# A change to a kernel

A Trainium2 kernel in raw Bass. Each change is traced through the code before it is run; then its result is given, and at the end why.

## The inputs

From the reference program:

~~~python
D_MODEL = 2048
BATCH = 1
SEQ = 1024
DEPTH = 1
CHUNK = 64
EPS = 1e-6
S5_WIDTH = D_MODEL // 2
S5_GROUP = 16
S5_GROUPS = S5_WIDTH // S5_GROUP
S5_STATE = 64
S5_DT_MIN = 1e-3
S5_DT_MAX = 1e-1
RET_HEADS = 8
RET_WIDTH = D_MODEL // 2
RET_V_HEAD = RET_WIDTH // RET_HEADS
RET_QK_HEAD = RET_V_HEAD // 2
RET_QK = RET_HEADS * RET_QK_HEAD
ROPE_BASE = 10000.0
COL_SIZES = (S5_WIDTH, S5_WIDTH, RET_QK, RET_QK, RET_WIDTH, RET_WIDTH, D_MODEL, D_MODEL)
IN_COLS = 2 * S5_WIDTH + 2 * RET_QK + 2 * RET_WIDTH + 2 * D_MODEL
SPLIT_IDX = (S5_WIDTH,
             2 * S5_WIDTH,
             2 * S5_WIDTH + RET_QK,
             2 * S5_WIDTH + 2 * RET_QK,
             2 * S5_WIDTH + 2 * RET_QK + RET_WIDTH,
             2 * S5_WIDTH + 2 * RET_QK + 2 * RET_WIDTH,
             2 * S5_WIDTH + 2 * RET_QK + 2 * RET_WIDTH + D_MODEL)
kernel_name = "hybrid_s5_retention_gated_block"
_drawn_inputs = setup_inputs
def setup_inputs(seed: int = 0) -> dict:
    key = jax.random.key(seed)
    ks = jax.random.split(key, 20)
    f32 = jnp.float32
    nrm = lambda k, s: jax.random.normal(k, s, f32)
    x = nrm(ks[0], (BATCH, SEQ, D_MODEL))
    norm_pre = 1.0 + 0.01 * nrm(ks[1], (DEPTH, D_MODEL))
    w_in = nrm(ks[2], (DEPTH, D_MODEL, IN_COLS)) * D_MODEL ** -0.5
    lam_re = -0.5 + 0.01 * nrm(ks[3], (DEPTH, S5_GROUPS, S5_STATE))
    lam_im = (math.pi * jnp.arange(S5_STATE, dtype=f32))[None, None, :] + 0.01 * nrm(ks[4], (DEPTH, S5_GROUPS, S5_STATE))
    log_step = jax.random.uniform(ks[5], (DEPTH, S5_GROUPS), f32, math.log(S5_DT_MIN), math.log(S5_DT_MAX))
    s5_b_re = nrm(ks[6], (DEPTH, S5_GROUPS, S5_STATE, S5_GROUP)) * (2 * S5_GROUP) ** -0.5
    s5_b_im = nrm(ks[7], (DEPTH, S5_GROUPS, S5_STATE, S5_GROUP)) * (2 * S5_GROUP) ** -0.5
    s5_c_re = nrm(ks[8], (DEPTH, S5_GROUPS, S5_GROUP, S5_STATE)) * (2 * S5_STATE) ** -0.5
    s5_c_im = nrm(ks[9], (DEPTH, S5_GROUPS, S5_GROUP, S5_STATE)) * (2 * S5_STATE) ** -0.5
    s5_d = nrm(ks[10], (DEPTH, S5_WIDTH))
    w_glu = nrm(ks[11], (DEPTH, S5_WIDTH, S5_WIDTH)) * S5_WIDTH ** -0.5
    b_glu = 0.01 * nrm(ks[12], (DEPTH, S5_WIDTH))
    w_proj_s5 = nrm(ks[13], (DEPTH, S5_WIDTH, D_MODEL)) * S5_WIDTH ** -0.5
    w_proj_ret = nrm(ks[14], (DEPTH, RET_WIDTH, D_MODEL)) * RET_WIDTH ** -0.5
    w_out = nrm(ks[15], (DEPTH, D_MODEL, D_MODEL)) * D_MODEL ** -0.5
    norm_post = 1.0 + 0.01 * nrm(ks[16], (DEPTH, D_MODEL))
    return {"x": x, "norm_pre": norm_pre, "w_in": w_in, "lam_re": lam_re, "lam_im": lam_im,
            "log_step": log_step, "s5_b_re": s5_b_re, "s5_b_im": s5_b_im, "s5_c_re": s5_c_re,
            "s5_c_im": s5_c_im, "s5_d": s5_d, "w_glu": w_glu, "b_glu": b_glu,
            "w_proj_s5": w_proj_s5, "w_proj_ret": w_proj_ret, "w_out": w_out, "norm_post": norm_post}
def setup_inputs(seed=0):
    import zlib
    import numpy as np
    out = dict(_drawn_inputs(seed))
    spreads = {}
    factors = {'norm_pre': 10.707,
     'lam_re': 64.0,
     'lam_im': 17.397,
     'log_step': 18.164,
     's5_b_re': 34.561,
     's5_b_im': 33.483,
     's5_c_re': 34.828,
     's5_c_im': 35.524,
     'b_glu': 28.37,
     'norm_post': 46.858}
    for name, (base, spread) in spreads.items():
        noise = np.random.default_rng([zlib.crc32(name.encode()), seed]).standard_normal(out[name].shape)
        drawn = base * np.exp(spread * noise) if base else spread * noise
        out[name] = __import__('jax').numpy.asarray(drawn.astype(out[name].dtype))
    for name, factor in factors.items():
        out[name] = (out[name] * factor).astype(out[name].dtype)
    return out
~~~

## The kernel

This version passes the check below. Parts that the changes do not touch are left out, as marked.

~~~python
import math
from contextlib import ExitStack
import numpy as np
import concourse.bass as bass
from concourse import mybir
F32 = mybir.dt.float32
F32R = mybir.dt.float32r
I32 = mybir.dt.int32
ALU = mybir.AluOpType
ACT = mybir.ActivationFunctionType
AX_X = mybir.AxisListType.X
P = 128
D_MODEL = 2048
SEQ = 1024
# ... lines 15 to 17 left out
GROUP = 16
GROUPS = S5_WIDTH // GROUP
HEADS = 8
V_HEAD = S5_WIDTH // HEADS
QK_HEAD = V_HEAD // 2
ROPE_BASE = 10000.0
HALF = SEQ // 2
COLS = 512
STEP = 8
CHUNKS = SEQ // STEP
# ... lines 28 to 33 stand in the diff
TILES = (8, 8, 8, 8, 8, 8, 8, 4, 8, 8, 4, 4, 4, 4, 8, 8)
BASE = tuple(7 * sum(TILES[:g]) for g in range(len(TILES) + 1))
# ... lines 36 to 38 left out
GU, GV, GZR, GZS, GGS0, GQK, GGS1, GGLU, GGR0, GGR1, GWS0, GWS1, GWR0, GWR1, GO0, GO1 = range(16)
ROWS_OUT = (GV, GO0, GO1)
ORDER = tuple((0, 5, 1, 2, 3, 4, 6) if g == GU else tuple(range(7)) for g in range(len(TILES)))
OP_BASE = {GU: 0, GO0: 56, GGLU: 112, GWS0: 140, GWR0: 168}
A21_RET = 196
OPS = 200
RING = 3
ROWS_OF = (slice(0, 4), slice(4, 6), slice(6, 8))
# ... lines 47 to 54 stand in the diff
    g = max(i for i in range(len(TILES)) if BASE[i] <= s)
    slot, k = divmod(s - BASE[g], TILES[g])
# ... lines 57 to 90 left out
def dve_before(g):
    return sum(len(dve_takes(i)) for i in range(g))
def dve_count(g, p):
    return dve_before(g) + dve_takes(g).index(p) + 1
# ... lines 95 to 98 left out
GATE_STEP = {BASE[GWS0 + n // 4] + GATE_AT[GWS0 + n // 4][n % 4]: n for n in range(16)}
ADD_STEP = {BASE[GWS0 + n // 4] + ADD_AT[GWS0 + n // 4][n % 4]: n for n in range(16)}
def loads_until(g, k):
# ... lines 102 to 108 stand in the diff
        def sem(name):
            return ctx.enter_context(nc.semaphore(name))
        bx = sb("bx", [P, 8, COLS])
        by = sb("by", [P, 8, COLS])
# ... lines 113 to 120 left out
        eye_sb = sb("eye_sb", [P, P])
# ... lines 122 to 137 left out
        psum = ctx.enter_context(nc.psum_tensor("psum", [P, 8, COLS], F32))
        def area(a, n):
            return work[:, a:a + n]
# ... lines 141 to 143 left out
        (lam_r, lam_i, step_sb, par_re, par_im, d_sb, s0, s1, s2, s3, s4, s5, s6, s7, s8, s9) = [
# ... lines 145 to 168 stand in the diff
        g_step = [keep[:, 1 - n // 2, 1024 * (n % 2):1024 * (n % 2) + 1024] for n in range(4)]
        g_t = area(0, 8192).rearrange("p (j t c) -> p j t c", j=8, t=STEP)
# ... lines 171 to 212 left out
        powers_ready = sem("powers_ready")
# ... lines 214 to 224 left out
        act_evac, dve_evac, half_evac = sem("act_evac"), sem("dve_evac"), sem("half_evac")
        shaped = sem("shaped")
# ... lines 227 to 240 stand in the diff
        shifted_act, shifted_dve = sem("shifted_act"), sem("shifted_dve")
# ... lines 242 to 300 left out
        def side_banks(g):
            a = 4 - 4 * (g % 2)
            return psum[:, a:a + 4, :]
        def product_banks(g, p):
# ... lines 305 to 312 stand in the diff
            return state[:, 1:CHUNKS + 1, r, 4 * j:4 * j + 4].rearrange("p c k -> p k c")
        def permuted(g):
            return g in (GU, GZS)
# ... lines 316 to 326 left out
        def op_block(first, n=4):
# ... lines 328 to 333 left out
        def _(sp):
# ... lines 335 to 425 left out
            def load_mats(n):
                if n in (3, 4):
                    sp.wait_ge(summed, sums_before(GQK, 6, 4 * (n - 3) + 3) + 1)
                if n >= 4:
                    sp.wait_ge(y_mat_loaded[n % 4], 32)
                if n >= 5:
# ... lines 432 to 441 stand in the diff
                sp.dma_start(in_mats[:, j % 6, :], m2d[j]).then_inc(mat_loaded[j % 4], 16)
            def load_zs(n):
# ... lines 444 to 446 left out
                sp.dma_start(zs_ring[:, n % 2, :].rearrange("p (k m) -> p k m", k=4),
                             spill[1, i, 4 * c:4 * c + 4].rearrange("k p m -> p k m")).then_inc(zs_loaded[n % 2], 16)
# ... lines 449 to 483 left out
            for s in range(STEPS):
# ... lines 485 to 531 left out
                    load_b22(g, k)
# ... lines 533 to 564 stand in the diff
                    sp.wait_ge(kept_stored[2], store_until(GQK, 2))
                if g == GQK and at in (36, 44, 52, 53, 55):
# ... lines 567 to 574 left out
                if g == GGS1 and 6 <= at < 14:
                    sp.dma_start(g_t[:, at - 6], turned[8 + at - 6].rearrange("(t q c) -> q t c", t=STEP, q=P)).then_inc(g_loaded, 16)
# ... lines 577 to 639 left out
        def _(pool):
# ... lines 641 to 644 left out
            def then(ins):
                steps[0] += 1
                ins.then_inc(power_step, 1)
                pool.wait_ge(power_step, steps[0])
            def ts(dst, src, a, op, b=None, op2=ALU.bypass):
                if b is None:
                    then(pool.tensor_scalar(dst, src, a, None, op))
                else:
                    then(pool.tensor_scalar(dst, src, a, b, op, op2))
            def tt(dst, a, b, op):
                then(pool.tensor_tensor(dst, a, b, op))
# ... lines 656 to 750 left out
            pool.tensor_copy(s9, s8).then_inc(powers_ready, 1)
            for p in (A11, S4, S3, A12, A22):
                pool.wait_ge(op_stored[p], 32)
            pool.wait_ge(split, 2 * BASE[GV])
# ... lines 755 to 772 stand in the diff
                pool.dma_start(op_block(OP_BASE[GGLU] + 4 * op), src.rearrange("p (k m) -> p k m", k=4)).then_inc(glu_ops_stored, 16)
# ... lines 774 to 810 left out
        def _(act):
# ... lines 812 to 977 left out
            def scale_row(n, half):
                act.wait_ge(rows_normed, 2)
# ... lines 980 to 1011 stand in the diff
# ... lines 1012 to 1014 left out
                for par in range(2 if j < 2 else 1):
                    src = state[64 * par:64 * par + 64, 0:CHUNKS, 1, 4 * j:4 * j + 4].rearrange("p c k -> p k c")
                    A.activation(sc_ring[64:128, j % 2, par::2, :], src, ACT.Copy).then_inc(shifted_act, 1)
            def take_y():
                act.wait_ge(kept_stored[1], store_until(GQK, 1))
# ... lines 1020 to 1032 left out
            def retain():
                act.wait_ge(kept_stored[1], store_until(GGR0, 1))
                act.wait_ge(kept_stored[2], store_until(GGR0, 2))
                for n in range(BLOCKS):
# ... lines 1037 to 1054 left out
                    for a in range(4):
                        last = A.activation(o_n[:, 0, a, :], o_n[:, 0, a, :], ACT.Copy, scale=o_rstd[:, n % 2, a:a + 1])
                    last.then_inc(o_scaled_act, 1)
            ROW_AT = (8, 9, 11, 12, 17, 18, 19, 20)
            for s in range(STEPS + TAIL):
# ... lines 1060 to 1071 stand in the diff
                    take_first()
# ... lines 1073 to 1100 left out
                if BASE[GV] + 5 <= s < BASE[GV] + 13 and (s - BASE[GV] - 5) % 2 == 0:
                    store(GU, 6, [(s - BASE[GV] - 5) // 2])
                over = ended(s - 10)
                if over and 3 <= over[1] < 6 and over[0] == GQK:
# ... lines 1105 to 1112 stand in the diff
                    shift(1)
                if s == BASE[GO1] + 36:
# ... lines 1115 to 1127 left out
        def _(dve):
            V = nc.vector
            steps = [0]
            def then(ins):
                steps[0] += 1
                ins.then_inc(setup_step, 1)
                dve.wait_ge(setup_step, steps[0])
            def ts(dst, src, a, op, b=None, op2=ALU.bypass):
                if b is None:
                    then(V.tensor_scalar(dst, src, a, None, op))
                else:
# ... lines 1139 to 1164 stand in the diff
                return a.unsqueeze(2).broadcast_to([P, GROUPS, GROUP])
            def inputs_scaled(n):
                if n == 0:
                    dve.wait_ge(params_loaded, 4 * 16)
# ... lines 1169 to 1215 stand in the diff
                        dve.wait_ge(m3_ready, part)
                    tt(m3_tmp, coefs(cc_q), pows(pow_im), ALU.mult)
                else:
                    V.tensor_tensor(stage, stage, m3_tmp, ALU.subtract).then_inc(m3_ready, 1)
            then(V.memset(eps_sb[:, :], EPS))
            dve.wait_ge(gain_loaded, 16)
            def invert(i):
                n = 1 - i
                dve.wait_ge(std_ready, 2 * n + 1)
                V.reciprocal(x_rstd[:, i, :], x_rstd[:, i, :]).then_inc(rstd_ready, 1)
# ... lines 1226 to 1301 left out
            def sum_m_tile(k):
                dve.wait_ge(gated, 14 if k >= 4 else 16)
                V.tensor_tensor(s_out(k // 4)[:, COLS * (k % 4):COLS * (k % 4) + COLS], m_t[:, 1, k, :], m_t[:, 1, 8 + k, :],
                                ALU.add).then_inc(s_ready, 1)
            def sum_m(p, n):
# ... lines 1307 to 1309 left out
                if p == S2:
                    dve.wait_ge(s_kept[n], 48)
                    V.tensor_tensor(s_n, s_n, m_t[:, 0, ks, :], ALU.subtract).then_inc(s_ready, 1)
                elif p == S4:
                    dve.wait_ge(s_kept[n], 64)
                    V.tensor_tensor(s_n, m_t[:, 0, k2, :], s_n, ALU.subtract).then_inc(s_ready, 1)
# ... lines 1316 to 1334 stand in the diff
                                  ).then_inc(state_in_dve, 1)
# ... lines 1336 to 1550 left out
            for s in range(STEPS + TAIL):
# ... lines 1552 to 1563 left out
                if s < STEPS and TILES[g] == 4 and p == 4:
# ... lines 1565 to 1572 stand in the diff
                    evacuate(GO1, 5)
# ... lines 1574 to 1576 left out
                    weights_summed(step_of(g, 6, k))
# ... lines 1578 to 1585 stand in the diff
                    take_states()
                if over == (GQK, 6):
# ... lines 1588 to 1642 left out
                if g == GO0:
# ... lines 1644 to 1648 left out
                        sum_m(S4, (at - 22) // 4)
# ... lines 1650 to 1678 stand in the diff
                    shift(s - BASE[GQK] - 54)
# ... lines 1680 to 1724 left out
        def _(pe):
# ... lines 1726 to 1733 left out
            def banks_free(g, p):
# ... lines 1735 to 1744 left out
                elif p == 1:
                    if g:
                        pe.wait_ge(act_evac, 4 * g)
# ... lines 1748 to 1751 left out
                elif p in (2, 3, 4):
                    pe.wait_ge(act_evac, 4 * g + p - 1)
                elif g == GU and p == 6:
                    pe.wait_ge(dve_evac, dve_count(g, 3))
                elif p in (5, 6) and g != GU:
# ... lines 1757 to 1765 stand in the diff
                if g == GZS and p == 1:
# ... lines 1767 to 1799 left out
            def multiply_last():
                for n in range(4):
                    cols = slice(P * n, P * n + P)
                    for s in (STEPS - 2, STEPS - 1):
                        r = s % RING
                        for part in range(3):
# ... lines 1806 to 1810 left out
                            b = b_lo if part == 2 else b_hi
# ... lines 1812 to 1834 stand in the diff
                for b in range(16):
# ... lines 1836 to 1838 left out
                    if b == 12:
                        pe.wait_ge(act_evac, 4 * GZS)
# ... lines 1841 to 1895 left out
            def retain():
                pe.wait_ge(cleared, 2)
                for n in range(BLOCKS):
# ... lines 1899 to 1914 left out
                    for a in range(4 if n else 0):
                        for par in range(2):
                            rows = slice(64 * par, 64 * par + 64)
                            last = T.matmul(psum[:, 4 + par, 128 * a:128 * a + 128], q_xi[rows, a, :], ret_state[rows, a, :],
                                            start=False, stop=(a == 3), skip_group_check=True)
                            if a == 3:
                                last.then_inc(o_full, 1)
                    if n + 1 < BLOCKS:
# ... lines 1923 to 1929 stand in the diff
                                last = T.matmul(psum[64 * par:64 * par + 64, 1, 128 * a:128 * a + 128],
                                                k_zeta[:, 64 * hd:64 * hd + 64],
                                                v_row[:, n, V_HEAD * hd:V_HEAD * hd + V_HEAD], start=True, stop=True)
                        last.then_inc(kv_full, 1)
                    if n + 2 < BLOCKS:
                        turn_k(n + 1)
# ... lines 1936 to 1943 stand in the diff
                    outputs()
                if s == BASE[GGR0] + 53:
                    pe.wait_ge(dve_evac, dve_before(GGR1))
# ... lines 1947 to 1971 left out
    gdec = np.repeat(np.exp(BLOCK * log_g).reshape(4, 2).T, QK_HEAD, axis=0)
# ... lines 1973 to 1977 left out
    both = np.stack([np.cos(angle.astype(np.float64)), np.sin(angle.astype(np.float64))], 1)
    both = np.tile(both, (P // half, 1, 1)).reshape(P, 2, 2, HALF).transpose(2, 0, 1, 3)
    return np.ascontiguousarray(both, dtype=np.float32)
def layouts(x, norm_pre, w_in, lam_re, lam_im, log_step, s5_b_re, s5_b_im, s5_c_re, s5_c_im,
# ... lines 1982 to 1986 left out
    at = np.cumsum([0, S5_WIDTH, S5_WIDTH, 512, 512, S5_WIDTH, S5_WIDTH, D_MODEL, D_MODEL])
    part = [w[:, a:b] for a, b in zip(at[:-1], at[1:])]
    turn = (P * np.arange(8)[:, None] + np.arange(P).reshape(8, GROUP).T.reshape(1, -1)).reshape(-1)
    rot = np.arange(512).reshape(HEADS, 2, QK_HEAD // 2).transpose(1, 0, 2).reshape(-1)
    gs, gr = units(part[6]), units(part[7])
# ... lines 1992 to 1998 left out
        return np.ascontiguousarray(np.concatenate([a.T, a.T], axis=0))
    def stack(a, b):
        both = np.concatenate([a.transpose(1, 0, 2), b.transpose(1, 0, 2)], axis=0)
# ... lines 2002 to 2008 stand in the diff
    dmat, zeta, xi, gdec = retention_tables()
    xs = x[0]
    arrays = {
# ... lines 2012 to 2020 left out
        "b_ri": stack(br, bi), "b_ir": stack(bi, br),
        "c_ri": stack(cr, ci), "c_ir": stack(ci, cr),
# ... lines 2023 to 2028 stand in the diff
# ... lines 2029 to 2032 left out
    args = {n: nc.dram_tensor(f"in_{n}", a.shape, F32, kind="ExternalInput").ap() for n, a in arrays.items()}
    args["aops"] = nc.dram_tensor("aops", (OPS, P, COLS), F32, kind="Internal").ap()
# ... lines 2035 to 2041 stand in the diff
    args["out"] = nc.dram_tensor("out_rows", (SEQ // P, P, D_MODEL), F32, kind="ExternalOutput").ap()
    build_program(nc, **args)
    r = run_bass_kernel_spmd(nc, [{f"in_{n}": a for n, a in arrays.items()}], core_ids=[0])
    return r.results[0]["out_rows"].reshape(1, SEQ, D_MODEL)
~~~

## The check

Each version is built for the chip and then run in the instruction-level simulator with its race detector on. The run must end, and the outputs must be finite and agree with the reference within bounds. A version can fail by a data race, a semaphore race, a deadlock, NaN or inf, wrong values, a read of memory that it has not written, or a refusal by the build. The simulator fills memory that was never written with NaN and refuses most reads of bytes that still belong to an earlier tile.

## Change 1, to the kernel above

~~~diff
--- before.py
+++ after.py
@@ -28,6 +28,7 @@
 HC = CHUNKS // 2
 BLOCK = 128
 BLOCKS = SEQ // BLOCK
+LEAD = GROUP * (STEP - 1)
 A11, S1, S2, S4, S3, A12, A22 = range(7)
 NAMES = ("u", "v", "zr", "zs", "gs0", "qk", "gs1", "glu", "gr0", "gr1",
          "ws0", "ws1", "wr0", "wr1", "out0", "out1")
@@ -47,8 +48,8 @@
 A_RING = 4
 TAIL = 16
 KEEP = {3: 2, 4: 1, 5: 0, 6: 3}
-EARLY = ((GV, 6), (GGR0, 6))
-HALVES = (GV, GGR0)
+EARLY = ((GGR0, 6),)
+HALVES = (GGR0,)
 HALF_OF = (0, 1, 0, 1)
 COL_OF = (0, 1, 1, 0)
 def place(s):
@@ -102,7 +103,7 @@
     return sum(t > k for t in TILES[:g + 1])
 def build_program(nc, x, xT, wstream, gain_in, gain_out, b_glu, lam_re, lam_im, log_step,
                   b_ri, b_ir, c_ri, c_ir, d_rep, signs, eye, ones, dmat, zeta, xi,
-                  gdec, rope, aops, spill, vrows, turned, m1d, m1p, m2d, m3d, out):
+                  gdec, rope, b_turned, aops, spill, vrows, turned, qrep, padded, m1p, m2d, m3d, out):
     with ExitStack() as ctx:
         def sb(name, shape, dt=F32):
             return ctx.enter_context(nc.sbuf_tensor(name, shape, dt))
@@ -145,24 +146,26 @@
             small[:, 64 * n:64 * n + 64] for n in range(16)]
         pow_re = area(21568, 576).rearrange("p (j g) -> p j g", j=9)
         pow_im = area(22144, 576).rearrange("p (j g) -> p j g", j=9)
-        window = area(0, 8192).rearrange("p (g i h) -> p g i h", g=GROUPS, i=STEP)
+        m3_all = area(0, 9216).rearrange("p (g t h) -> p g t h", g=GROUPS, t=STEP + 1)
         def by_gh(a):
             return area(a, 1024).rearrange("p (g h) -> p g h", g=GROUPS)
-        bb_p, bb_q, b_tmp, b_tmp2, cc_p, cc_q = [by_gh(8192 + 1024 * n) for n in range(6)]
-        zeros = area(11264, 1024)
-        turner = area(8192, 2304).rearrange("p (r s n) -> p r s n", r=2, s=8)
-        win_tmp = area(14336, 1024).rearrange("p (g i h) -> p g i h", g=8, i=STEP)
+        bb_p, bb_q, b_tmp, cc_p, cc_q = [by_gh(a) for a in (9216, 10240, 12288, 13312, 14336)]
+        zeros = area(12288, 8 * LEAD).rearrange("p (j m) -> p j m", j=8)
+        m3_tmp = area(15360, 1152).rearrange("p (g t h) -> p g t h", g=8, t=STEP + 1)
+        rates = area(16512, 512).rearrange("p (i g) -> p i g", i=STEP)
+        rates_turned = area(17024, 512).rearrange("p (b n) -> p b n", b=4)
+        d_diag = area(20544 + 64 * 14, 128).rearrange("p (j h) -> p j h", j=8)
+        lags = area(10240, 2048).rearrange("p (j r m) -> p j r m", j=8, r=2)
+        b_ring = area(12288, 2048).rearrange("p (s g c n) -> p s g c n", s=2, g=8, c=2)
+        rate_ring = area(14336, 2048).rearrange("p (s g c n) -> p s g c n", s=2, g=8, c=2)
+        m2_tmp = area(9216, 1024).rearrange("p (g c n) -> p g c n", g=8, c=2)
         powers_tmp = area(16384, 1024).rearrange("p (n g) -> p n g", n=16)
-        lags = area(15360, 1024)
-        m2_stage = area(16448, 4096).rearrange("p (s g n) -> p s g n", s=4, g=8)
-        m3_stage = [area(16448 + 1024 * n, 1024).rearrange("p (g t h) -> p g t h", g=8, t=STEP) for n in range(2)]
-        m3_tmp = area(18496, 1024).rearrange("p (g t h) -> p g t h", g=8, t=STEP)
+        m2_stage = area(16448, 4096).rearrange("p (s g c n) -> p s g c n", s=4, g=8, c=2)
         u_step = area(0, 8192).rearrange("p (g c) -> p g c", g=GROUPS)
         state = area(8192, 64 * (CHUNKS + 1)).rearrange("p (c r k) -> p c r k", c=CHUNKS + 1, r=2)
         mat_ring = area(16448, 4096).rearrange("p (s n) -> p s n", s=4)
         in_mats = area(16448, 6144).rearrange("p (s n) -> p s n", s=6)
         sc_ring = area(20544, 2048).rearrange("p (s g c) -> p s g c", s=2, g=8)
-        m1_turned = area(20544, 2048).rearrange("p (s n) -> p s n", s=2)
         y_mats = [mat_ring[:, 0:2, :], mat_ring[:, 2:4, :], keep[:, 2, :].rearrange("p (s n) -> p s n", s=2),
                   bz[:, 0:4, :].rearrange("p (s k) m -> p s (k m)", s=2),
                   bz[:, 4:8, :].rearrange("p (s k) m -> p s (k m)", s=2)]
@@ -227,14 +230,14 @@
         rotated = sem("rotated")
         kept_stored = [sem(f"kept_stored{b}") for b in range(4)]
         setup_step = sem("setup_step")
-        window_ready = sem("window_ready")
-        m2_full, m2_copied, m2_stored = sem("m2_full"), sem("m2_copied"), [sem(f"m2_stored{n}") for n in range(4)]
-        turner_ready, lags_taken, cleared, m1_stored = sem("turner_ready"), sem("lags_taken"), sem("cleared"), sem("m1_stored")
+        rates_ready, rates_full, rates_copied, rates_stored = [sem(f"rates_{w}") for w in ("ready", "full", "copied", "stored")]
+        factors_loaded = [sem(f"factors_loaded{n}") for n in range(2)]
+        m2_ready, m2_stored = sem("m2_ready"), [sem(f"m2_stored{n}") for n in range(4)]
+        lag_full, lags_kept, lags_ready = sem("lag_full"), sem("lags_kept"), sem("lags_ready")
+        cleared, m1_stored = sem("cleared"), sem("m1_stored")
         m3_ready, m3_stored = sem("m3_ready"), [sem(f"m3_stored{n}") for n in range(2)]
         mat_loaded = [sem(f"mat_loaded{n}") for n in range(4)]
         step_in_full = sem("step_in_full")
-        m1_raw, m1_kept = [[sem(f"{what}{n}") for n in range(2)] for what in ("m1_raw", "m1_kept")]
-        m1_ready = sem("m1_ready")
         y_mat_loaded = [sem(f"y_mat_loaded{n}") for n in range(4)]
         state_in_act, state_in_dve = sem("state_in_act"), sem("state_in_dve")
         scan_done = sem("scan_done")
@@ -305,8 +308,6 @@
             if g == GU:
                 return psum[:, 0:4, :] if p in (1, 3, 6) else psum[:, 4:8, :]
             return side_banks(g) if p in (1, 3, 5) else main_banks(g)
-        def turned_bank(b):
-            return psum[:, b % 8, 0:288].rearrange("p (g n) -> p g n", g=2)
         def state_bank(b):
             return 4 + b % 4 if b < 12 else b % 4
         def states_of(j, r):
@@ -432,10 +433,16 @@
                     sp.wait_ge(y_full, n - 4)
                 sp.dma_start(y_mats[n % 5][:, 0, :], m1p[n]).then_inc(y_mat_loaded[n % 4], 16)
                 sp.dma_start(y_mats[n % 5][:, 1, :], m3d[n]).then_inc(y_mat_loaded[n % 4], 16)
-            def load_m1(n):
-                if n >= 2:
-                    sp.wait_ge(m1_ready, n - 1)
-                sp.dma_start(mat_ring[:, n % 2, :], m1d[n].rearrange("p t m -> p (t m)")).then_inc(m1_raw[n % 2], 16)
+            def load_factors(j):
+                if j == 0:
+                    sp.wait_ge(rates_stored, 8 * 16)
+                    sp.wait_ge(m3_ready, 8)
+                    sp.wait_ge(m1_stored, 16)
+                if j >= 2:
+                    sp.wait_ge(m2_ready, j - 1)
+                sp.dma_start(b_ring[:, j % 2].rearrange("p g c n -> p (g c n)"), b_turned[j]).then_inc(factors_loaded[j % 2], 16)
+                sp.dma_start(rate_ring[:, j % 2].rearrange("p g c n -> p (g c n)"),
+                             qrep.rearrange("i h n -> (i h) n")[:, 1024 * j:1024 * j + 1024]).then_inc(factors_loaded[j % 2], 16)
             def load_m2(j):
                 if j >= 4:
                     sp.wait_ge(mat_loaded[j % 4], 16)
@@ -533,32 +540,29 @@
                 if p == 2 and TILES[g] == 4:
                     load_b21(g, k)
                 if g == GZR and at == 20:
-                    sp.wait_ge(m2_full, 32)
+                    sp.wait_ge(lag_full, 4)
+                    for n in range(2):
+                        sp.wait_ge(m3_stored[n], 64)
                     for b in range(4):
                         sp.wait_ge(kept_stored[b], store_until(GU, b))
                 if g == GZR and 20 <= at < 36 and at % 2 == 0:
                     j = (at - 20) // 2
                     sp.dma_start(u_step[:, 8 * j:8 * j + 8, :], turned[j].rearrange("(p g c) -> p g c", p=P, g=8)
                                  ).then_inc(s5_loaded, 16)
-                if g == GZR and at == 44:
+                if g == GZR and (at in (5, 6) or 14 <= at < 36 and at % 4 == 2):
+                    load_factors(at - 5 if at < 14 else (at - 6) // 4)
+                if g == GZR and at == 47:
                     for n in range(4):
                         sp.wait_ge(m2_stored[n], 32)
-                    for n in range(2):
-                        sp.wait_ge(m3_stored[n], 64)
-                if g == GZR and 44 <= at < 56 and at % 2 == 0:
-                    load_m2((at - 44) // 2)
+                if g == GZR and 47 <= at < 53:
+                    load_m2(at - 47)
                 if g == GZS and at == 4:
                     for j in range(6, 8):
                         sp.wait_ge(step_in_full, 2 * (j - 6) + 2)
                         load_m2(j)
-                if g == GZS and at == 12:
+                if g == GQK and at == 14:
                     sp.wait_ge(step_in_full, 16)
-                    sp.wait_ge(m1_stored, 15 * 16)
-                if g == GZS and 12 <= at < 44 and at % 4 == 0:
-                    load_m1((at - 12) // 4)
-                if g == GQK and at == 14:
-                    for n in range(2):
-                        sp.wait_ge(m1_kept[n], 4 * 16)
+                    sp.wait_ge(m1_stored, 17 * 16)
                 if g == GQK and 14 <= at < 16:
                     sp.dma_start(rope_sb[:, at - 14], rope[at - 14]).then_inc(rope_loaded, 16)
                 if g == GQK and at == 52:
@@ -755,18 +759,21 @@
             for dst, src in ((bb_p, b_ri), (bb_q, b_ir), (cc_p, c_ri), (cc_q, c_ir)):
                 pool.dma_start(dst.rearrange("p g h -> p (g h)"), src).then_inc(params_loaded, 16)
             pool.wait_ge(cleared, 1)
-            for t in range(STEP - 1):
-                low = GROUP * (t + 1)
-                pool.dma_start(m1d[:, low:, t, :].rearrange("j p m -> p j m"),
-                               zeros[low:, :].rearrange("p (j m) -> p j m", j=8)).then_inc(m1_stored, 16)
-            pool.wait_ge(lags_taken, 32)
-            for t in range(STEP):
-                low = GROUP * (t + 1)
-                pool.dma_start(m1d[:, 0:low, t, :].rearrange("j p m -> p j m"),
-                               lags[P - low:, :].rearrange("p (j m) -> p j m", j=8)).then_inc(m1_stored, 16)
+            pool.dma_start(padded.rearrange("j r m -> r j m")[:, :, 0:LEAD], zeros).then_inc(m1_stored, 16)
             for j in range(8):
                 pool.wait_ge(m3_ready, j + 1)
-                pool.dma_start(m3d[j], m3_stage[j % 2].rearrange("p g t h -> p (g t h)")).then_inc(m3_stored[j % 2], 16)
+                pool.dma_start(m3d[j].rearrange("p (g m) -> p g m", g=8),
+                               m3_all[:, 8 * j:8 * j + 8, 1:STEP + 1, :].rearrange("p g t h -> p g (t h)")).then_inc(m3_stored[j % 2], 16)
+            pool.wait_ge(lags_ready, 1)
+            by_row = padded.rearrange("j (h g) m -> g h j m", g=8)
+            for a in range(8):
+                rows = slice(16 * a, 16 * a + 16)
+                pool.dma_start(by_row[a][:, :, LEAD:LEAD + P], lags[rows, :, a % 2, :]).then_inc(m1_stored, 16)
+            pool.wait_ge(m1_stored, 9 * 16)
+            for t in range(STEP):
+                first = LEAD - GROUP * t
+                pool.dma_start(m1p[:, GROUP * t:GROUP * t + GROUP, :].rearrange("j h (g m) -> j (h g) m", g=8),
+                               padded[:, :, first:first + P]).then_inc(m1_stored, 16)
             for n, op in enumerate((S1, S2, S3, S4)):
                 pool.wait_ge(g_summed, n + 1)
                 src = s_glu[n] if n < 3 else s_glu[0]
@@ -980,32 +987,27 @@
                 act.wait_ge(gained, 7)
                 A.activation(o_row[:, n, half_row(half)], o_row[:, n, half_row(half)], ACT.Copy, scale=rstd_out[:, n:n + 1]
                              ).then_inc(row_scaled, 1)
-            def take_m2(bs):
-                for b in bs:
-                    j = b // 4
-                    act.wait_ge(m2_full, b + 1)
-                    if b >= 16 and b % 4 == 0:
-                        act.wait_ge(m2_stored[j % 4], 16)
-                    A.activation(m2_stage[:, j % 4, 2 * (b % 4):2 * (b % 4) + 2, :], turned_bank(b)[:, :, 0:128], ACT.Copy
-                                 ).then_inc(m2_copied, 1)
-                    if b % 4 == 3:
-                        act.wait_ge(m2_copied, b + 1)
-                        act.dma_start(m2d[j].rearrange("p (s n) -> p s n", s=8), m2_stage[:, j % 4]
-                                      ).then_inc(m2_stored[j % 4], 16)
+            def take_rates():
+                act.wait_ge(rates_full, 1)
+                A.activation(rates_turned.rearrange("p b n -> p (b n)"), psum[:, 3, :], ACT.Copy).then_inc(rates_copied, 1)
+                act.wait_ge(rates_copied, 1)
+                for i in range(STEP):
+                    rows = slice(64 * (i % 2), 64 * (i % 2) + 64)
+                    act.dma_start(qrep[i].rearrange("h (g n) -> g h n", g=GROUPS),
+                                  rates_turned[rows, i // 2, :].unsqueeze(1).broadcast_to([GROUPS, GROUP, P])).then_inc(rates_stored, 16)
+            def take_lags():
+                for n in range(4):
+                    act.wait_ge(lag_full, n + 1)
+                    A.activation(lags[:, 2 * n:2 * n + 2].rearrange("p j r m -> p (j r m)"), psum[:, n, :], ACT.Copy).then_inc(lags_kept, 1)
+            def store_m2(j):
+                act.wait_ge(m2_ready, j + 1)
+                act.dma_start(m2d[j], m2_stage[:, j % 4].rearrange("p g c n -> p (g c n)")).then_inc(m2_stored[j % 4], 16)
             def take_states():
+                act.wait_ge(m1_stored, 9 * 16)
                 for j in range(8):
                     act.wait_ge(step_in_full, 2 * j + 1)
                     A.activation(states_of(j, 0), psum[:, state_bank(2 * j), :].rearrange("p (k c) -> p k c", k=4), ACT.Copy
                                  ).then_inc(state_in_act, 1)
-            def turn_m1(n):
-                act.wait_ge(m1_raw[n % 2], 16 * (n // 2 + 1))
-                if n >= 2:
-                    act.wait_ge(m1_kept[n % 2], 16 * (n // 2))
-                A.activation(m1_turned[:, n % 2, :].rearrange("p (g t h) -> p g t h", g=8, t=STEP),
-                             mat_ring[:, n % 2, :].rearrange("p (t h g) -> p g t h", t=STEP, g=8), ACT.Copy
-                             ).then_inc(m1_ready, 1)
-                act.wait_ge(m1_ready, n + 1)
-                act.dma_start(m1p[n], m1_turned[:, n % 2, :]).then_inc(m1_kept[n % 2], 16)
             def shift(j):
                 if j == 0:
                     act.wait_ge(scan_done, 4 * CHUNKS + 1)
@@ -1060,12 +1062,14 @@
                 over = ended(s - 3)
                 if over in EARLY:
                     evacuate(*over)
-                if over == (GV, 6):
-                    take_m2(range(16))
                 if s < STEPS:
                     heads(s)
-                if over == (GV, 6):
-                    take_m2(range(16, 32))
+                if s == BASE[GV] + 54:
+                    take_rates()
+                if s == BASE[GZR]:
+                    take_lags()
+                if BASE[GZR] + 12 <= s < BASE[GZR] + 44 and (s - BASE[GZR]) % 4 == 0:
+                    store_m2((s - BASE[GZR] - 12) // 4)
                 if s in ROW_AT:
                     square_row(ROW_AT.index(s))
                 if s == 9:
@@ -1105,8 +1109,6 @@
                     store(*over)
                 if s == BASE[GGS1] + 26:
                     store(GQK, 6)
-                if BASE[GZS] <= s < BASE[GZS] + 56 and (s - BASE[GZS]) in range(18, 50, 4):
-                    turn_m1((s - BASE[GZS] - 18) // 4)
                 if s == BASE[GQK] + 55:
                     shift(0)
                 if s == BASE[GGS1]:
@@ -1139,26 +1141,32 @@
                     then(V.tensor_scalar(dst, src, a, b, op, op2))
             def tt(dst, a, b, op):
                 then(V.tensor_tensor(dst, a, b, op))
-            def inverse_rates():
-                dve.wait_ge(powers_ready, 1)
-                tt(s1, lam_r, lam_r, ALU.mult)
-                tt(s2, lam_i, lam_i, ALU.mult)
-                tt(s1, s1, s2, ALU.add)
-                then(V.reciprocal(s1, s1))
-            def factors():
-                ts(s0, pow_re[:, 1, :], -1.0, ALU.add)
-                tt(s2, s0, lam_r, ALU.mult)
-                tt(s3, pow_im[:, 1, :], lam_i, ALU.mult)
-                tt(s2, s2, s3, ALU.add)
-                tt(par_re, s2, s1, ALU.mult)
-                tt(s2, pow_im[:, 1, :], lam_r, ALU.mult)
-                tt(s3, s0, lam_i, ALU.mult)
-                tt(s2, s2, s3, ALU.subtract)
-                tt(par_im, s2, s1, ALU.mult)
-            def scan_factors():
-                for par in range(2):
+            def inverse_rates(n):
+                if n == 0:
+                    dve.wait_ge(powers_ready, 1)
+                    tt(s1, lam_r, lam_r, ALU.mult)
+                    tt(s2, lam_i, lam_i, ALU.mult)
+                elif n == 1:
+                    tt(s1, s1, s2, ALU.add)
+                    then(V.reciprocal(s1, s1))
+                else:
+                    ts(s0, pow_re[:, 1, :], -1.0, ALU.add)
+            def factors(n):
+                if n == 0:
+                    tt(s2, s0, lam_r, ALU.mult)
+                    tt(s3, pow_im[:, 1, :], lam_i, ALU.mult)
+                    tt(s2, s2, s3, ALU.add)
+                elif n == 1:
+                    tt(par_re, s2, s1, ALU.mult)
+                    tt(s2, pow_im[:, 1, :], lam_r, ALU.mult)
+                    tt(s3, s0, lam_i, ALU.mult)
+                else:
+                    tt(s2, s2, s3, ALU.subtract)
+                    tt(par_im, s2, s1, ALU.mult)
+            def scan_factors(n):
+                for par in (n // 2,):
                     rows = slice(64 * par, 64 * par + 64)
-                    for r in range(2):
+                    for r in (n % 2,):
                         then(V.tensor_copy(scan_re[rows, r, :], pow_re[rows, 8, par::2]))
                         ts(scan_im[rows, r, :], pow_im[rows, 8, par::2], -1.0 if r else 1.0, ALU.mult)
             def by_group(a):
@@ -1169,47 +1177,58 @@
                     then(V.tensor_scalar(cc_p, cc_p, sign_sb[:, 0:1], None, ALU.mult))
                     then(V.tensor_scalar(bb_q, bb_q, sign_sb[:, 1:2], None, ALU.mult))
                 elif n == 1:
-                    tt(b_tmp, bb_p, by_group(par_im), ALU.mult)
+                    tt(bb_p, bb_p, by_group(par_re), ALU.mult)
                 elif n == 2:
-                    tt(bb_p, bb_p, by_group(par_re), ALU.mult)
+                    tt(b_tmp, bb_q, by_group(par_im), ALU.mult)
                 elif n == 3:
-                    tt(b_tmp2, bb_q, by_group(par_im), ALU.mult)
-                elif n == 4:
-                    tt(bb_p, bb_p, b_tmp2, ALU.add)
-                elif n == 5:
-                    tt(bb_q, bb_q, by_group(par_re), ALU.mult)
-                elif n == 6:
-                    tt(bb_q, bb_q, b_tmp, ALU.subtract)
+                    tt(bb_p, bb_p, b_tmp, ALU.add)
                 else:
                     V.memset(zeros, 0.0).then_inc(cleared, 1)
-            def window_part(n):
+            def rate_part(n):
+                top, low = slice(0, 64), slice(64, 128)
+                def over_steps(a):
+                    return a.unsqueeze(1).broadcast_to([P, STEP, GROUPS])
+                if n == 0:
+                    then(V.tensor_copy(s4[top], par_re[top]))
+                    then(V.tensor_copy(s4[low], par_im[low]))
+                    then(V.tensor_scalar(s5[top], par_im[top], -1.0, None, ALU.mult))
+                    then(V.tensor_copy(s5[low], par_re[low]))
+                elif n == 1:
+                    tt(rates, over_steps(s4), pow_re[:, 0:8][:, ::-1, :], ALU.mult)
+                elif n == 2:
+                    tt(rates_turned.rearrange("p b n -> p (b n)").rearrange("p (i g) -> p i g", i=STEP), over_steps(s5),
+                       pow_im[:, 0:8][:, ::-1, :], ALU.mult)
+                else:
+                    V.tensor_tensor(rates, rates, rates_turned.rearrange("p b n -> p (b n)").rearrange("p (i g) -> p i g", i=STEP),
+                                    ALU.add).then_inc(rates_ready, 1)
+            def m2_part(n):
                 part, what = divmod(n, 3)
-                gs = slice(8 * part, 8 * part + 8)
-                def pows(a):
-                    return a[:, 0:8, gs][:, ::-1, :].rearrange("p i g -> p g i").unsqueeze(3).broadcast_to([P, 8, STEP, GROUP])
-                def coefs(a):
-                    return a[:, gs, :].unsqueeze(2).broadcast_to([P, 8, STEP, GROUP])
+                stage, b_j, rate_j = m2_stage[:, part % 4], b_ring[:, part % 2], rate_ring[:, part % 2]
+                def both(c):
+                    return rate_j[:, :, c:c + 1, :].broadcast_to([P, 8, 2, 64])
                 if what == 0:
-                    tt(window[:, gs], coefs(bb_p), pows(pow_re), ALU.mult)
+                    dve.wait_ge(factors_loaded[part % 2], 32 * (part // 2 + 1))
+                    if part >= 4:
+                        dve.wait_ge(m2_stored[part % 4], 16)
+                    tt(stage, b_j, both(0), ALU.mult)
                 elif what == 1:
-                    tt(win_tmp, coefs(bb_q), pows(pow_im), ALU.mult)
-                else:
-                    V.tensor_tensor(window[:, gs], window[:, gs], win_tmp, ALU.add).then_inc(window_ready, 1)
-                    dve.wait_ge(window_ready, part + 1)
+                    if part:
+                        dve.wait_ge(m2_ready, part)
+                    else:
+                        dve.wait_ge(lag_full, 4)
+                    tt(m2_tmp, b_j[:, :, ::-1, :], both(1), ALU.mult)
+                else:
+                    tt(stage[:, :, 0, :], stage[:, :, 0, :], m2_tmp[:, :, 0, :], ALU.subtract)
+                    V.tensor_tensor(stage[:, :, 1, :], stage[:, :, 1, :], m2_tmp[:, :, 1, :], ALU.add).then_inc(m2_ready, 1)
             def m3_part(n):
                 part, what = divmod(n, 3)
                 gs = slice(8 * part, 8 * part + 8)
                 def pows(a):
-                    return a[:, 1:9, gs].rearrange("p t g -> p g t").unsqueeze(3).broadcast_to([P, 8, STEP, GROUP])
+                    return a[:, :, gs].rearrange("p t g -> p g t").unsqueeze(3).broadcast_to([P, 8, STEP + 1, GROUP])
                 def coefs(a):
-                    return a[:, gs, :].unsqueeze(2).broadcast_to([P, 8, STEP, GROUP])
-                stage = m3_stage[part % 2]
+                    return a[:, gs, :].unsqueeze(2).broadcast_to([P, 8, STEP + 1, GROUP])
+                stage = m3_all[:, gs]
                 if what == 0:
-                    if part == 0:
-                        for b in range(4):
-                            dve.wait_ge(m2_stored[b], 32)
-                    if part >= 2:
-                        dve.wait_ge(m3_stored[part % 2], 16 * (part // 2))
                     tt(stage, coefs(cc_p), pows(pow_re), ALU.mult)
                 elif what == 1:
                     if part:
@@ -1316,19 +1335,12 @@
                 else:
                     dve.wait_ge(s_ready, s_order(GO0, S1, 4 * n + 3))
                     V.tensor_tensor(m_t[:, 1, ks, :], m_t[:, 0, ks, :], m_t[:, 1, ks, :], ALU.subtract).then_inc(s_ready, 1)
-            def place_eye(r):
-                V.tensor_copy(turner[:, r, :, 0:P], eye_sb[:, :].unsqueeze(1).broadcast_to([P, 8, P])).then_inc(turner_ready, 1)
-            def place_outputs(j):
-                V.tensor_copy(turner[:, j % 2, :, P:P + GROUP], cc_p[:, 8 * j:8 * j + 8, :]).then_inc(turner_ready, 1)
-            def take_lags(bs):
-                for b in bs:
-                    j, first = b // 4, 2 * (b % 4)
-                    dve.wait_ge(m2_copied, b + 1)
-                    place = lags.rearrange("p (j h g) -> p j g h", j=8, g=8)[:, j, first:first + 2, :]
-                    V.tensor_tensor(place, place, turned_bank(b)[:, :, P:P + GROUP], ALU.add).then_inc(lags_taken, 1)
-                    if b % 4 == 3 and j + 2 < 8:
-                        place_outputs(j + 2)
+            def add_d():
+                dve.wait_ge(lags_kept, 4)
+                V.tensor_tensor(lags[:, :, :, 0:GROUP], lags[:, :, :, 0:GROUP],
+                                d_diag.unsqueeze(2).broadcast_to([P, 8, 2, GROUP]), ALU.add).then_inc(lags_ready, 1)
             def take_states():
+                dve.wait_ge(m1_stored, 9 * 16)
                 for j in range(8):
                     dve.wait_ge(step_in_full, 2 * j + 2)
                     V.tensor_copy(states_of(j, 1), psum[:, state_bank(2 * j + 1), :].rearrange("p (k c) -> p k c", k=4)
@@ -1565,8 +1577,8 @@
                     weights_summed(step_of(g, 6, k))
                 if scanning:
                     scan_sum(c, 0)
-                if s == BASE[GZR] + 2:
-                    take_lags(range(16))
+                if s == BASE[GZR] + 1:
+                    add_d()
                 if s == BASE[GGR1] + 2:
                     decay_scores(1)
                 if ended(s - 3) == (GO1, 5):
@@ -1578,8 +1590,6 @@
                 if scanning:
                     scan_sum(c, 1)
                 over = ended(s - 3)
-                if over == (GV, 6):
-                    take_lags(range(16, 32))
                 if over and over[1] in dve_takes(over[0]) and over not in ((GU, 5), (GO1, 5)):
                     evacuate(*over)
                 if over == (GZR, 6):
@@ -1650,29 +1660,29 @@
                     if at in (28, 30):
                         sum_m(S3, (at - 28) // 2)
                 if g == GV:
-                    if at == 4:
-                        inverse_rates()
-                    if at == 5:
-                        factors()
-                    if at == 6:
-                        scan_factors()
-                    if at in (8, 9, 11, 12, 14, 15, 17, 18):
-                        inputs_scaled((8, 9, 11, 12, 14, 15, 17, 18).index(at))
-                    if 20 <= at < 56 and (at - 20) % 3 < 2:
-                        window_part((at - 20) // 3 * 2 + (at - 20) % 3)
-                    if at in (53, 54):
-                        place_eye(at - 53)
-                        place_outputs(at - 53)
-                    if at == 55:
+                    if 5 <= at < 8:
+                        inverse_rates(at - 5)
+                    if 8 <= at < 11:
+                        factors(at - 8)
+                    if at in (9, 11, 12, 13, 14):
+                        inputs_scaled((9, 11, 12, 13, 14).index(at))
+                    if 14 <= at < 18:
+                        rate_part(at - 14)
+                    if at == 18:
                         dve.wait_ge(consts_loaded, 6 * 16)
-                        tt(lags.rearrange("p (j h g) -> p j h g", j=8, h=GROUP),
-                           eye_sb[:, P - GROUP:P].unsqueeze(1).unsqueeze(3).broadcast_to([P, 8, GROUP, 8]),
-                           d_sb.rearrange("p (j g) -> p j g", j=8).unsqueeze(2).broadcast_to([P, 8, GROUP, 8]), ALU.mult)
+                        tt(d_diag, d_sb[:, 0:8].unsqueeze(2).broadcast_to([P, 8, GROUP]),
+                           d_sb[:, 16:32].unsqueeze(1).broadcast_to([P, 8, GROUP]), ALU.mult)
+                    if 19 <= at < 51 and (at - 19) % 4 < 3:
+                        m3_part((at - 19) // 4 * 3 + (at - 19) % 4)
+                    if 19 <= at < 35 and (at - 19) % 4 == 3:
+                        scan_factors((at - 19) // 4)
                 if g == GZR:
-                    if 4 <= at < 40 and (at - 4) % 3 < 2:
-                        m3_part((at - 4) // 3 * 2 + (at - 4) % 3)
+                    if 8 <= at < 40 and at % 4 < 3:
+                        m2_part((at - 8) // 4 * 3 + at % 4)
                     if at == 41:
-                        dve.wait_ge(m1_stored, 15 * 16)
+                        for n in range(2):
+                            dve.wait_ge(m3_stored[n], 64)
+                        dve.wait_ge(lag_full, 4)
                         V.memset(state[:, 0], 0.0).then_inc(scan_done, 1)
                         V.memset(ret_state[:, :, :], 0.0).then_inc(cleared, 1)
                 if s in (BASE[GQK] + 54, BASE[GQK] + 55):
@@ -1757,9 +1767,7 @@
                     pe.wait_ge(dve_evac, dve_count(g, p - 2))
             def between_done(g, p):
                 if g == GZR and p == 0:
-                    pe.wait_ge(lags_taken, 28)
-                if g == GZR and p == 1:
-                    pe.wait_ge(lags_taken, 32)
+                    pe.wait_ge(lags_kept, 4)
                 if g == GZS and p == 0:
                     pe.wait_ge(state_in_act, 6)
                     pe.wait_ge(state_in_dve, 6)
@@ -1812,23 +1820,26 @@
                             done = T.matmul(main_banks(GO1)[:, n, :], a[:, r, cols], b[:, r, :], start=False,
                                             stop=s == STEPS - 1 and part == 2, skip_group_check=True)
                     done.then_inc(bank_done, 1)
-            def turn_windows():
-                pe.wait_ge(dve_evac, dve_before(GZR))
-                pe.wait_ge(window_ready, 8)
-                for b in range(32):
-                    j = b // 4
-                    if b == 4:
-                        pe.wait_ge(half_evac, 1)
-                    if b == 6:
-                        pe.wait_ge(act_evac, 4 * GZR)
-                    if b >= 8:
-                        pe.wait_ge(lags_taken, b - 7)
-                    if b % 4 == 0:
-                        pe.wait_ge(turner_ready, 4 if j < 2 else j + 3)
-                    for a in range(2):
-                        w = window[:, 2 * b + a].rearrange("p i h -> p (i h)")
-                        done = T.matmul(turned_bank(b)[:, a, :], w, turner[:, j % 2, 2 * (b % 4) + a, :], start=True, stop=True)
-                    done.then_inc(m2_full, 1)
+            def turn_rates():
+                pe.wait_ge(dve_evac, dve_count(GV, 5))
+                pe.wait_ge(rates_ready, 1)
+                for n in range(4):
+                    last = T.transpose(psum[:, 3, P * n:P * n + P], rates[:, 2 * n:2 * n + 2, :].rearrange("p i g -> p (i g)"),
+                                       eye_sb[:, :])
+                last.then_inc(rates_full, 1)
+            def make_lags():
+                pe.wait_ge(m3_ready, 8)
+                for j in range(8):
+                    if j == 6:
+                        pe.wait_ge(rates_copied, 1)
+                    for r in range(2):
+                        cols = slice(256 * (j % 2) + P * r, 256 * (j % 2) + P * r + P)
+                        for q in range(4):
+                            two = bb_p[:, 8 * j + 2 * q:8 * j + 2 * q + 2, :].rearrange("p g h -> p (g h)")
+                            done = T.matmul(psum[32 * q:32 * q + 32, j // 2, cols], two,
+                                            m3_all[:, 8 * j + 2 * q + r, 0:STEP, :].rearrange("p t h -> p (t h)"), start=True, stop=True)
+                    if j % 2:
+                        done.then_inc(lag_full, 1)
             def step_inputs():
                 pe.wait_ge(dve_evac, dve_before(GZS))
                 pe.wait_ge(s5_loaded, 11 * 16)
@@ -1923,7 +1934,7 @@
                         scores(n + 1)
                         pe.wait_ge(k_zeta_ready, n + 1)
                         if n == 0:
-                            pe.wait_ge(half_evac, 2)
+                            pe.wait_ge(half_evac, 1)
                         for a in range(4):
                             for par in range(2):
                                 hd = 2 * a + par
@@ -1936,8 +1947,10 @@
                     if n:
                         turn_o(n - 1)
             for s in range(STEPS):
-                if s == BASE[GZR]:
-                    turn_windows()
+                if s == BASE[GV] + 52:
+                    turn_rates()
+                if s == BASE[GV] + 54:
+                    make_lags()
                 if s == BASE[GZS]:
                     step_inputs()
                 if s == BASE[GGS1]:
@@ -2002,7 +2015,10 @@
         return np.ascontiguousarray(both.reshape(P, -1))
     br, bi = s5_b_re[0], s5_b_im[0]
     cr, ci = s5_c_re[0].transpose(0, 2, 1), s5_c_im[0].transpose(0, 2, 1)
-    d = np.tile(s5_d[0].reshape(GROUPS, GROUP).T, (STEP, 1))
+    d = np.zeros((P, 64), np.float32)
+    d[:, 0:8] = s5_d[0].reshape(8, 8, GROUP).transpose(1, 2, 0).reshape(P, 8)
+    d[:, 16:32] = np.tile(np.eye(GROUP, dtype=np.float32), (8, 1))
+    b_rows = np.stack([br, bi], axis=1).transpose(3, 0, 1, 2).reshape(GROUP, 8, 1024).transpose(1, 0, 2)
     signs = np.ones((P, 2), np.float32)
     signs[64:, 0] = -1.0
     signs[:64, 1] = -1.0
@@ -2023,6 +2039,7 @@
         "d_rep": d, "signs": signs, "eye": np.eye(P, dtype=np.float32),
         "ones": np.ones((P, P), np.float32),
         "dmat": dmat, "zeta": zeta, "xi": xi, "gdec": gdec, "rope": rope_table(),
+        "b_turned": np.tile(b_rows, (1, STEP, 1)),
     }
     return {n: np.ascontiguousarray(a) for n, a in arrays.items()}
 def kernel(**inputs):
@@ -2035,7 +2052,8 @@
     args["spill"] = nc.dram_tensor("spill", (7, 2, 8, P, COLS), F32, kind="Internal").ap()
     args["vrows"] = nc.dram_tensor("vrows", (8, P, 1024), F32, kind="Internal").ap()
     args["turned"] = nc.dram_tensor("turned", (16, P * SEQ), F32, kind="Internal").ap()
-    args["m1d"] = nc.dram_tensor("m1d", (8, P, STEP, P), F32, kind="Internal").ap()
+    args["qrep"] = nc.dram_tensor("qrep", (STEP, GROUP, GROUPS * P), F32, kind="Internal").ap()
+    args["padded"] = nc.dram_tensor("padded", (8, P, LEAD + P), F32, kind="Internal").ap()
     args["m1p"] = nc.dram_tensor("m1p", (8, P, 1024), F32, kind="Internal").ap()
     args["m2d"] = nc.dram_tensor("m2d", (8, P, 1024), F32, kind="Internal").ap()
     args["m3d"] = nc.dram_tensor("m3d", (8, P, 1024), F32, kind="Internal").ap()
~~~

### Trace

1. Diff in order.
 - `LEAD` = 112. `EARLY` and `HALVES` drop GV.
 - The work views are re-cut: `m3_all`, `lags`, `b_ring`, `rate_ring`, `m2_tmp`, `rates`, `rates_turned`, `d_diag`, `m2_stage`.
 - The window/turner/m1d path and its semaphores go. `rates_*`, `factors_loaded`, `m2_ready` and `lag_*` come in; `m1_stored` stays with a new count.
 - SP: `load_factors` replaces `load_m1`, and the GZR, GZS and GQK waits change.
 - Pool: one zeros DMA, `m3d` stores, eight `padded` stores, eight `m1p` stores.
 - ACT: `take_rates`, `take_lags`, `store_m2`, a wait in `take_states`. DVE: finer setup, `rate_part`, `m2_part`, nine-power `m3_part`, `add_d`.
 - PE: `turn_rates`, `make_lags`, `half_evac` 2 becomes 1.
 - Host: a new `d`, `b_turned`, DRAM `qrep` and `padded`.

2. Work offsets. `m3_all` 0–9216, `bb_p` 9216–10240, `bb_q` 10240–11264, `lags` 10240–12288, `b_tmp` 12288–13312, `zeros` 12288–13184, `cc_p` to 14336, `cc_q` to 15360, `m3_tmp` 15360–16512, `rates` 16512–17024, `rates_turned` to 17536, `b_ring` 12288–14336, `rate_ring` 14336–16384, `m2_tmp` 9216–10240, `m2_stage` 16448–20544. `d_diag` 21440–21568 fits s8 and s9 if `small` begins at 20544 (that line is left out); they are free after `powers_ready`, which DVE waits on first.

3. Are the M2 values right? `rates` holds par·pow (real on top, imaginary below) with the steps reversed. Four transposes put row (i%2)·64+g, block i//2, into bank 3, and `qrep[i]` reads exactly those rows. `m2_part`: stage[0] = br·re − bi·im and stage[1] = bi·re + br·im. First trip part 0 uses ring 0 and `factors_loaded` 32; part 7 uses ring 1 and 32·4 = 128, which four pairs of loads reach. The values hold.

4. Are the lags right? For each j and q, two groups form 32 output rows in quadrant q, and r picks the other side's group. Row block a takes `a % 2`, the diagonal. `padded` row h·8+g, columns 112 + 16t; `m1p` step i begins at 112 − 16i, so t < i lands in the zeros. For t=7 `first` = 0, in bounds. `add_d` puts d[8j+g, h] on the lag-0 diagonal only. This agrees with the old placement.

5. PSUM. `turn_rates` writes bank 3 after `dve_count(GV, 5)`; GV's side banks are 0–3 and p=6 uses 4–7. `make_lags` fills bank j//2, and j=6 waits `rates_copied` before reusing bank 3. Each bank's read follows its `lag_full`, so ACT and PE do not share a bank. GZR p=0 uses main banks 0–3 and waits `lags_kept` 4; p=1 keeps `act_evac 4*g`. With GV out of `HALVES`, only GGR0 raises `half_evac`, and its wait is 1. Each matmul has start=True and stop=True, so cleared bits cost nothing.

6. Deadlock? ACT at GZR waits `lag_full`, PE at GV+54 waits `m3_ready` 8, and DVE's last `m3_part` is at GV+49 (19+28+2), before either. SP at GZR+5 waits on `rates_stored`, which ACT issues at GV+54. No cycle appears in the printed lines.

7. Buffer reuse. `m2_stage` over `rates` and `rates_turned`: part 0 waits `factors_loaded`, issued after `rates_stored` 128. `m2_tmp` over `bb_p`: waits `lag_full` 4. `u_step` over `m3_all`: `lag_full` 4 and `m3_stored` 64 twice, the totals. `lags` over `bb_q`: ACT follows PE, which follows `m3_ready` 8. `state` over `lags`: both `take_states` wait `m1_stored` 144. `in_mats` loads follow all `m2_stored` 32. Each closes.

8. `m2_stored` and `factors_loaded`: is any partial count shared by increments in flight together? Load j=2 waits `m2_ready` 1, which follows DVE's wait on j=0. `store_m2(4)` needs `m2_ready` 5, after DVE's `m2_stored` 16. Both are ordered. The existing `load_m2` likewise waits `mat_loaded[j % 4], 16` before adding to that semaphore, although slots 4 and 5 are free.

9. `m1_stored`. Pool issues the `zeros` DMA (+16), the `m3d` stores, `pool.wait_ge(lags_ready, 1)`, then eight `by_row` DMAs, each +16 on the same semaphore. Only afterwards does it `wait_ge(m1_stored, 9 * 16)`. SP in `load_factors(0)` does `sp.wait_ge(m1_stored, 16)`. Can a `by_row` DMA supply those 16? `lags_ready` comes from `add_d`, behind `lags_kept`, `lag_full` and `m3_ready` 8. None of these waits for the zeros DMA to finish: `m3_part` touches `m3_all` and `m3_tmp`, not the zeros. Nothing holds the `by_row` DMAs until SP's wait has passed either: `add_d` is at GZR+1 and SP's wait is at GZR+5, with no edge from SP to Pool between them.

10. Does the shared Pool queue order them? The Trainium skill's DMA page says two DMAs through the same queue are not ordered in completion, and that two DMAs in flight on one semaphore can fill each other's count. So 16 can be reached with the zeros DMA unfinished. `load_factors(0)` then writes `b_ring` slot 0 at 12288–13312, on top of `zeros` that the DMA still reads. The wait has no unique set of increments.

11. The later counts: 144 is exact for Pool, ACT and DVE, since the last eight DMAs follow Pool's own wait on 144; 17·16 = 272 is the total. Only the count of 16 is open.

12. Forecast: arithmetic, banks and the other reuse appear sound. The standing fault is `sp.wait_ge(m1_stored, 16)`, which nine DMAs can meet with nothing ordering the first before the rest. In time the zeros DMA would normally finish long before, so values would likely be right; the race detector is the likely first report, as a semaphore race, with a data race on the zeros behind it.

Verdict before the run: it fails with a semaphore race (chance of passing: 35 in 100).

### Result

The version failed with a semaphore race.

~~~text
SemaphoreRace: SP (I-395) waits for semaphore $185 m1_stored >= 16, which can be met by Pool (I-2832) (incremented it to 16) and also by Pool (I-2857) (incremented it to 144): on hardware the wait may pass after either.
~~~

## Trying a fix

Step 9 found it: SP's `m1_stored` >= 16 is met by Pool I-2832, likely the `zeros` DMA, or by I-2857, likely a `by_row` DMA. A repair can order the `by_row` increments after the first 16; one Pool wait does, keeping the later totals.

~~~diff
--- before.py
+++ after.py
@@ -766,4 +766,5 @@
                                m3_all[:, 8 * j:8 * j + 8, 1:STEP + 1, :].rearrange("p g t h -> p g (t h)")).then_inc(m3_stored[j % 2], 16)
             pool.wait_ge(lags_ready, 1)
+            pool.wait_ge(m1_stored, 16)
             by_row = padded.rearrange("j (h g) m -> g h j m", g=8)
             for a in range(8):
~~~

With the new wait only the `zeros` DMA can supply the first 16, and every `by_row` increment is ordered after it, so SP's wait has one meaning and `b_ring` stays behind the read of `zeros`. The totals 144 and 272 are unchanged, and the new wait needs only a DMA already issued, so it adds no cycle. The remaining risk is a second fault in the rebuilt path that the semaphore race hid, such as a reuse resting on left-out lines. Chance of passing: 77 in 100.

The patched version passed the check.

The run confirms that one Pool wait removes the race and that no further fault shows in the simulator; the patched version was not run on a chip. The patch cures the fault. It gives up the overlap of the `by_row` stores with a zeros DMA that has not yet landed. Ordering the `by_row` increments after the first 16 is one repair, not the only one. A semaphore for the zeros DMA alone would mend it too and keep that overlap, if one is free or can be freed for it, SP waits on it in `load_factors(0)`, Pool waits on it before the `m1p` stores, which read the zeros in `padded`, and the remaining totals of `m1_stored` drop by 16; no run tested it.

## Why change 1 failed

The rule that decides the case comes from the message, and the Trainium skill's DMA page agrees: DMAs in flight on one semaphore can fill each other's count. Before the change the printed waits on `m1_stored` asked for 15·16, the total of its seven zero stores and eight lag stores, so no partial count had to name one DMA.

A chip is exposed too: fifteen zeros increments plus one from a `by_row` store could release SP while the last engine still reads `zeros`, and `b_ring` slot 0 overwrites those bytes. That needs a zeros DMA delayed by many steps; not run.

The trace in hindsight. The forecast was right about the semaphore race. Steps 9 and 10 decided it and hold. Step 5 on `half_evac` and step 6 on cycles rest partly on lines left out. The second fault named in step 12, `b_ring` written over `zeros` still being read, shares this root; the patched version does not have it, because there 16 proves the zeros DMA done. The pass of the patched version, which differs by one wait, also settles within the simulator the doubts on lags, M2 values, banks, buffer reuse and deadlock.

To carry over. When a change puts several DMAs on one semaphore and another engine waits for the first one's count, check that every further increment of that semaphore is ordered either after the increments which the wait counts or after the wait itself. A wait on the issuing engine before its next DMA, as here, is one way; an edge from the waiting engine back to the issuing one is another, and a semaphore of its own for the first DMA avoids the question.
